# A change to a kernel

A Trainium2 kernel in raw Bass. Each change is traced through the code before it is run; then its result is given, and at the end why.

## The inputs

From the reference program:

~~~python
D_MODEL = 1024
BATCH = 1
SEQ = 2048
DEPTH = 2
CHUNK = 64
N_META = 16
Q_BLOCK = 128
N_MIXERS = 2
MLA_HEADS = 16
QK_NOPE = 64
QK_ROPE = 32
V_HEAD = 64
Q_LORA = 384
KV_LORA = 256
MLA_WIDTH = MLA_HEADS * V_HEAD
MLA_IN = Q_LORA + KV_LORA + QK_ROPE + MLA_WIDTH
ROPE_BASE = 10000.0
CONV_WIDTH = D_MODEL
CONV_K = 3
CONV_IN = 4 * CONV_WIDTH
DN_ALPHA = (2 * DEPTH) ** 0.25
DN_BETA = (8 * DEPTH) ** -0.25
N_MLA_LAYERS = (DEPTH + 1) // 2
N_CONV_LAYERS = DEPTH // 2
LN_EPS = 1e-5
RMS_EPS = 1e-6
NEG_INF = -1e30
kernel_name = 'chunked_mla_shortconv_deepnorm_trunk'
_drawn_inputs = setup_inputs
def setup_inputs(seed: int = 0) -> dict:
    key = jax.random.key(seed)
    ks = jax.random.split(key, 20)
    f32 = jnp.float32
    nrm = lambda k, shape, s: jax.random.normal(k, shape, f32) * s
    x = nrm(ks[0], (BATCH, SEQ, D_MODEL), 1.0)
    offset = jax.random.randint(ks[1], (BATCH, 1), 0, 8, dtype=jnp.int32) * CHUNK
    positions = (offset + jnp.arange(SEQ, dtype=jnp.int32)[None, :]).astype(jnp.int32)
    meta_tokens = nrm(ks[2], (N_META, D_MODEL), 1.0)
    ln_g = 1.0 + nrm(ks[3], (DEPTH, D_MODEL), 0.02)
    ln_b = nrm(ks[4], (DEPTH, D_MODEL), 0.02)
    mla_w_in = nrm(ks[5], (N_MLA_LAYERS, D_MODEL, MLA_IN), D_MODEL ** -0.5)
    mla_q_norm_g = 1.0 + nrm(ks[6], (N_MLA_LAYERS, Q_LORA), 0.02)
    mla_w_uq = nrm(ks[7], (N_MLA_LAYERS, Q_LORA, MLA_HEADS * (QK_NOPE + QK_ROPE)), Q_LORA ** -0.5)
    mla_kv_norm_g = 1.0 + nrm(ks[8], (N_MLA_LAYERS, KV_LORA), 0.02)
    mla_w_uk = nrm(ks[9], (N_MLA_LAYERS, KV_LORA, MLA_HEADS * QK_NOPE), KV_LORA ** -0.5)
    mla_w_uv = nrm(ks[10], (N_MLA_LAYERS, KV_LORA, MLA_HEADS * V_HEAD), KV_LORA ** -0.5 * DN_BETA)
    mla_w_o = nrm(ks[11], (N_MLA_LAYERS, MLA_WIDTH, D_MODEL), MLA_WIDTH ** -0.5 * DN_BETA)
    conv_w_in = nrm(ks[12], (N_CONV_LAYERS, D_MODEL, CONV_IN), D_MODEL ** -0.5)
    conv_w = nrm(ks[13], (N_CONV_LAYERS, CONV_K, CONV_WIDTH), CONV_K ** -0.5)
    conv_w_out = nrm(ks[14], (N_CONV_LAYERS, CONV_WIDTH, D_MODEL), CONV_WIDTH ** -0.5 * DN_BETA)
    return {'x': x, 'positions': positions, 'meta_tokens': meta_tokens,
            'ln_g': ln_g, 'ln_b': ln_b,
            'mla_w_in': mla_w_in, 'mla_q_norm_g': mla_q_norm_g, 'mla_w_uq': mla_w_uq,
            'mla_kv_norm_g': mla_kv_norm_g, 'mla_w_uk': mla_w_uk, 'mla_w_uv': mla_w_uv,
            'mla_w_o': mla_w_o,
            'conv_w_in': conv_w_in, 'conv_w': conv_w, 'conv_w_out': conv_w_out}
def setup_inputs(seed=0):
    import zlib
    import numpy as np
    out = dict(_drawn_inputs(seed))
    spreads = {}
    factors = {'meta_tokens': 8.0,
     'mla_w_in': 5.577,
     'mla_q_norm_g': 8.0,
     'mla_w_uq': 6.371,
     'mla_kv_norm_g': 8.0,
     'mla_w_uk': 6.791,
     'mla_w_uv': 5.574,
     'mla_w_o': 5.581}
    for name, (base, spread) in spreads.items():
        noise = np.random.default_rng([zlib.crc32(name.encode()), seed]).standard_normal(out[name].shape)
        drawn = base * np.exp(spread * noise) if base else spread * noise
        out[name] = __import__('jax').numpy.asarray(drawn.astype(out[name].dtype))
    for name, factor in factors.items():
        out[name] = (out[name] * factor).astype(out[name].dtype)
    return out
~~~

## The kernel

This version passes the check below. Parts that the changes do not touch are left out, as marked.

~~~python
import concourse.bass as bass
import numpy as np
from concourse import mybir
from collections import namedtuple
from contextlib import ExitStack
F32 = mybir.dt.float32
F32R = mybir.dt.float32r
I32 = mybir.dt.int32
ALU = mybir.AluOpType
ACT = mybir.ActivationFunctionType
AX = mybir.AxisListType.X
P = 128
D = 1024
KD = D // P
SEQ, META = 2048, 16
T = SEQ + META
PAD = P - META
TP = T + PAD
# ... lines 19 to 27 left out
HALF = 512
# ... lines 29 to 35 left out
def split_matmul(nc, out, w_hi, w_lo, x_hi, x_lo, start, stop):
    nc.tensor.matmul(out, w_hi, x_hi, start=start, stop=False)
    nc.tensor.matmul(out, w_hi, x_lo, start=False, stop=False)
    return nc.tensor.matmul(out, w_lo, x_hi, start=False, stop=stop)
# ... lines 40 to 43 left out
CA = 258
NCA = T // CA
CZ = 344
LAST_Z = 2 * NCA + T // CZ - 1
RAW_K = 6
# ... lines 49 to 72 left out
    slot, stores, after, at = [], [0] * STAGE, [], 0
    last, queries_stored = [None] * STAGE, []
# ... lines 75 to 97 left out
    last, loads, free, value = [-1] * 4, [0] * 4, [], []
# ... lines 99 to 131 left out
def stage_p(nc, own, dram):
# ... lines 133 to 136 left out
    with ExitStack() as ctx:
        sb = lambda n, s, d=F32: ctx.enter_context(nc.sbuf_tensor(n, s, d))
        sem = lambda n: ctx.enter_context(nc.semaphore(n))
# ... lines 140 to 144 left out
        banks = ctx.enter_context(nc.psum_tensor("p_banks", [P, 8, HALF], F32))
# ... lines 146 to 152 left out
        zx_raw = [by_rows(a) for a in (own.x_raw, small[:, 3 * CA:3 * CA + (KD - RAW_K) * CZ])]
        zx_hi = [by_rows(p_x[:, at:at + KD * CZ]) for at in (0, 2 * KD * CZ)]
        zx_lo = [[by_rows(a) for a in (p_x[:, KD * CZ:KD * CZ + RAW_K * CZ], p_x[:, KD * CZ + RAW_K * CZ:2 * KD * CZ])],
                 [by_rows(a) for a in (q_hi[:, 1, :], q_lo[:, 1, 0:(KD - RAW_K) * CZ])]]
        row_parts = (slice(0, RAW_K), slice(RAW_K, KD))
        uk_hi, uk_lo = region[:, 0:KKV * D], region[:, KKV * D:2 * KKV * D]
        const_in, x_in = sem("p_const_in"), sem("p_x_in")
# ... lines 160 to 162 left out
        x_hi_count = x_split_count = lambda g: g + 3 if g else 2
        w_in, w_hi_done, w_split = [sem(f"p_w_in{i}") for i in range(4)], sem("p_w_hi_done"), sem("p_w_split")
        consts_set, angle, sined = sem("p_consts_set"), sem("p_angle"), sem("p_sined")
        xh_done, x_split = sem("p_xh_done"), sem("p_x_split")
# ... lines 167 to 172 left out
        LAST_P = 2 * NCA - 1
# ... lines 174 to 205 left out
        def x_free(eng, g):
            if 2 <= g <= LAST_P:
                eng.wait_ge(proj, 3 * (g - 2) + 3)
            elif g == LAST_P + 1:
                eng.wait_ge(proj, 3 * LAST_P + 3)
            elif g == LAST_P + 2:
                eng.wait_ge(made, OUTS_OF["o", LAST_P][-1] + 1)
            elif g >= 2:
                eng.wait_ge(made, OUTS_OF["z", g - 2][-1] + 1)
        @block.sync
        def _(sp):
# ... lines 217 to 222 left out
            def load_x(g):
                sp.wait_ge(x_split, x_split_count(g - 1))
                if g <= LAST_P:
                    sp.dma_start(x_raw[:, :, :], x_a[g % NCA]).then_inc(x_in, 16)
                    return
                if g == LAST_P + 1:
                    for n in range(2):
                        sp.wait_ge(kr_out[n], 16 * (NCA // 2))
                for n in range(2):
                    sp.dma_start(zx_raw[n], x_z[g - LAST_P - 1, :, row_parts[n]]).then_inc(x_in, 16)
            def load_half(g, n):
                if g:
                    sp.wait_ge(x_split, n + 1)
# ... lines 236 to 265 left out
            load_x(2)
# ... lines 267 to 269 left out
            for kind, g in STEPS_P:
                if kind == "p":
# ... lines 272 to 275 left out
                        turn_tables(0, rot_in)
                        turn_tables(32, rot_doubled)
                    if 2 <= g < NCA:
                        store_key(g)
                    for i in range(LOADS_AT.get((kind, g), 0)):
# ... lines 281 to 288 stand in the diff
                    for n in range(2):
                        sp.wait_ge(kr_out[n], 16 * (NCA // 2))
                    for s in range(STAGE):
                        sp.wait_ge(stored[s], QUERIES_STORED[s])
                    sp.wait_ge(taken["DVE"], TAKEN[OUTS_OF["o", LAST_P][-1]])
                    sp.wait_ge(c_split, LAST_P + 1)
# ... lines 295 to 303 left out
                for n, r in enumerate(OUTS_OF[kind, g]):
# ... lines 305 to 308 left out
                    if n < LOADS_AT.get((kind, g), 0) and g != LAST_P:
                        load_piece(next_piece)
                        next_piece += 1
                if g == LAST_P:
                    load_piece(next_piece)
                    next_piece += 1
            assert next_piece == len(PIECES), next_piece
        @block.gpsimd
        def _(pool):
            nc.gpsimd.memset(means[:, 0, :], 1.0 / KVL).then_inc(consts_set, 1)
            nc.gpsimd.memset(means[:, 1, :], 1.0 / QL).then_inc(consts_set, 1)
# ... lines 320 to 333 stand in the diff
                    act.wait_ge(w_in[PIECES[i][2]], PIECE_IN[i])
                    if name == "uq":
                        act.wait_ge(made, OUTS_OF["o", NCA - 1][-1] + 1)
                    elif name == "x" and 8 <= n < 11:
                        act.wait_ge(proj, 3 * NCA)
                    elif name == "x" and n >= 11:
                        act.wait_ge(proj, 3 * (LAST_P + 1))
                    nc.scalar.activation(piece_to(i, 0), piece_raw(i), ACT.Copy).then_inc(w_hi_done, 1)
            def copies(g):
                for j in range(tiles_of(g)):
# ... lines 344 to 346 left out
                    nc.scalar.activation(craw[:, j, :], banks[:, j, 0:CA], ACT.Copy).then_inc(c_taken, 1)
# ... lines 348 to 350 left out
            def latent(g):
                act.wait_ge(normed, g + 1)
                nc.scalar.activation(latent_hi(g), craw[:, 0:tiles_of(g), :], ACT.Copy).then_inc(c_hi_done, 1)
            def take(r):
# ... lines 355 to 357 left out
                nc.scalar.activation(stage_of(r, rows), bank_of(r, rows), ACT.Silu if OUTS[r][2] == "z" else ACT.Copy,
                                     scale=SCALE if OUTS[r][2] == "q" else 1.0).then_inc(taken["ACT"], 1)
            def split_half(g, n):
                act.wait_ge(halves_in[g][n], 16)
                nc.scalar.activation(x_hi[:, g, 4 * n:4 * n + 4], x_raw[:, 4 * n:4 * n + 4, :], ACT.Copy).then_inc(xh_done, 1)
            def first_keys():
                act.wait_ge(first_in, FIRST_KEYS)
                act.wait_ge(made, OUTS_OF["o", LAST_P][-1] + 1)
                nc.scalar.activation(k_hi[:, 0, :], rot[:, :], ACT.Copy).then_inc(first_hi, 1)
                nc.scalar.activation(k_hi[64:P, 1, :], rot[64:P, :], ACT.Copy).then_inc(first_hi, 1)
            def first_queries():
                act.wait_ge(first_in, FIRST_KEYS + 48)
                nc.scalar.activation(q_hi[:, 0, :], rot[:, :], ACT.Copy).then_inc(first_hi, 1)
# ... lines 371 to 382 left out
            for kind, g in STEPS_P:
                if kind == "p":
                    if g == 0:
                        continue
                    if g == 1:
                        root(0)
                        split_x(2)
                        latent(0)
                        copies(1)
                        continue
                    if g < NCA:
                        copies(g)
                    if g < LAST_P:
                        split_x(g + 1)
# ... lines 397 to 404 stand in the diff
                    if kind == "z" and g < LAST_Z:
                        split_x(g + 1)
                    keys = g < NCA
                    if (kind, g) == ("o", 0):
# ... lines 409 to 419 left out
                        split_weights(extra[0:2])
                    for r in mine[0:1 if keys else 2]:
                        take(r)
                    if g == NCA:
# ... lines 424 to 429 stand in the diff
                        take(r)
                    if kind == "z" and g == KEYS_SPLIT:
                        first_keys()
                    if kind == "z" and g == QUERIES_SPLIT:
# ... lines 434 to 439 stand in the diff
                        latent(g + 1)
                    for r in mine[3 if keys else 6:]:
                        take(r)
                    if not keys and g > NCA:
                        split_weights(extra)
        @block.tensor
        def _(pe):
# ... lines 447 to 461 left out
            def project(g, tiles=range(3)):
                if g > 1:
                    pe.wait_ge(x_split, x_split_count(g))
                for j in tiles:
# ... lines 466 to 469 left out
                    for k in range(KD):
                        if g < 2 and j == 0 and k % 4 == 0:
                            pe.wait_ge(x_split, 2 * g + k // 4 + 1)
                        last = split_matmul(nc, banks[:, j, 0:CA], wx_hi[:, w, k * P:k * P + P], wx_lo[:, w, k * P:k * P + P],
# ... lines 474 to 477 left out
            def make(r):
# ... lines 479 to 483 left out
                if what == "k":
                    for k in range(KKV):
                        at = k * D + m * P
                        last = split_matmul(nc, bank, uk_hi[:, at:at + P], uk_lo[:, at:at + P],
                                            latent_hi(g)[:, k], latent_lo(g)[:, k], k == 0, k == KKV - 1)
                elif what == "v":
                    t0, _ = value_tiles(g)[m]
                    for k in range(KKV):
                        at = (2 * KKV + k) * D + half * HALF
                        last = split_matmul(nc, bank, value_latent(0, k, t0, rows), value_latent(1, k, t0, rows),
                                            region[:, at:at + HALF], region[:, at + KKV * D:at + KKV * D + HALF], k == 0, k == KKV - 1)
                elif what in "qr":
                    for k in range(KQ):
                        at = UQ_AT[r - OUTS_OF[kind, g][0]] + k * P
                        last = split_matmul(nc, bank, region[:, at:at + P], region[:, at + KQ * P:at + KQ * P + P],
                                            latent_hi(g)[:, k], latent_lo(g)[:, k], k == 0, k == KQ - 1)
                else:
                    w = W_SLOT[6 + m]
                    for k in range(KD):
                        last = split_matmul(nc, bank, wx_hi[:, w, k * P:k * P + P], wx_lo[:, w, k * P:k * P + P],
                                            zx_hi[g % 2][:, k], zx_lo[g % 2][k // RAW_K][:, k % RAW_K], k == 0, k == KD - 1)
                last.then_inc(made, 1)
            pe.wait_ge(consts_set, 2)
            for kind, g in STEPS_P:
# ... lines 508 to 510 left out
                if kind == "z":
                    pe.wait_ge(x_split, x_split_count(g))
                else:
                    pe.wait_ge(c_split, g + 1)
                for n, r in enumerate(OUTS_OF[kind, g]):
# ... lines 516 to 522 left out
                    if n == 1 and kind == "o" and g < LAST_P:
# ... lines 524 to 527 left out
        def _(dve):
            steps = [0]
            def then(ins):
                steps[0] += 1
                ins.then_inc(dve_step, 1)
                dve.wait_ge(dve_step, steps[0])
            def split_x(g):
                dve.wait_ge(xh_done, x_hi_count(g))
# ... lines 536 to 544 stand in the diff
                    dve.wait_ge(w_hi_done, i + 1)
                    nc.vector.tensor_tensor(piece_to(i, 1), piece_raw(i), piece_to(i, 0).bitcast(F32), ALU.subtract).then_inc(w_split, 1)
            def squares(g):
                n = tiles_of(g)
                dve.wait_ge(c_taken, copied_before(g + 1))
# ... lines 550 to 555 left out
            def rotate_key(g):
# ... lines 557 to 568 left out
                nc.vector.tensor_tensor(krs[32 * (g % 2):32 * (g % 2) + 32, :], kt[0:32, :], ksh[0:32, :], ALU.subtract).then_inc(k_sum, 1)
# ... lines 570 to 583 left out
            def latent(g):
                dve.wait_ge(c_hi_done, g + 1)
                nc.vector.tensor_tensor(latent_lo(g), craw[:, 0:tiles_of(g), :], latent_hi(g).bitcast(F32), ALU.subtract).then_inc(c_split, 1)
# ... lines 587 to 596 left out
            def split_half(g, n):
                dve.wait_ge(xh_done, 2 * g + n + 1)
                part = slice(4 * n, 4 * n + 4)
                ins = nc.vector.tensor_tensor(x_lo[:, g, part], x_raw[:, part, :], x_hi[:, g, part].bitcast(F32), ALU.subtract)
                ins.then_inc(x_split, 1)
            def first_keys():
                dve.wait_ge(first_hi, 2)
                nc.vector.tensor_tensor(k_lo[:, 0, :], rot[:, :], k_hi[:, 0, :].bitcast(F32), ALU.subtract).then_inc(first_split, 1)
                nc.vector.tensor_tensor(k_lo[64:P, 1, :], rot[64:P, :], k_hi[64:P, 1, :].bitcast(F32), ALU.subtract).then_inc(first_split, 1)
            def first_queries():
                dve.wait_ge(first_hi, 3)
                nc.vector.tensor_tensor(q_lo[:, 0, :], rot[:, :], q_hi[:, 0, :].bitcast(F32), ALU.subtract).then_inc(first_split, 1)
# ... lines 609 to 635 left out
            for kind, g in STEPS_P:
                if kind == "p":
                    if g == 0:
                        continue
                    if g == 1:
# ... lines 641 to 645 left out
                        split_x(2)
                    else:
                        if g < NCA:
                            squares(g)
                        if g < LAST_P:
                            split_x(g + 1)
# ... lines 652 to 659 stand in the diff
                        dve.wait_ge(rot_doubled, 64)
                        then(nc.vector.tensor_scalar(rot[:, :], rot[:, :], SCALE, None, ALU.mult))
                    continue
                if kind == "z":
                    if g < LAST_Z:
                        split_x(g + 1)
# ... lines 666 to 671 left out
                chain = g < LAST_P
                extra = list(PIECES_AT.get((kind, g), ()))
                if g >= NCA:
# ... lines 675 to 682 left out
                        newton(g + 1)
                    take(mine[1])
                    if chain:
                        normalise(g + 1)
# ... lines 687 to 693 stand in the diff
                if g == 0:
                    take(mine[0])
                    mean_taken(1)
                    take(mine[1])
# ... lines 698 to 732 left out
def own_memory(nc, ctx, outer, ident, meta_first, ground, big_hi, big_lo):
    sb = lambda n, s, d=F32: ctx.enter_context(nc.sbuf_tensor(n, s, d))
    sem = lambda n: outer.enter_context(nc.semaphore(n))
# ... lines 736 to 800 left out
    last = [letter for letter, late in zip(order, lagging) if late]
# ... lines 802 to 813 left out
def stage_b(nc, own, psum, dram):
# ... lines 815 to 819 left out
    with ExitStack() as ctx:
        sb = lambda n, s, d=F32: ctx.enter_context(nc.sbuf_tensor(n, s, d))
        sem = lambda n: ctx.enter_context(nc.semaphore(n))
# ... lines 823 to 849 left out
        half = lambda n: slice(64 * (n % 2), 64 * (n % 2) + 64)
# ... lines 851 to 953 left out
        def _(pool):
# ... lines 955 to 972 left out
            def split_keys(h):
# ... lines 974 to 977 left out
                nc.gpsimd.tensor_tensor(k_lo[0:64, h % 2, :], raw[0:64, :], k_hi[0:64, h % 2, :].bitcast(F32), ALU.subtract).then_inc(k_split, 1)
                pool.wait_ge(k_split, h)
            def split_queries(h):
                pool.wait_ge(raw_in, queries_loaded(h))
                hi_then(round_hi(nc, q_hi[:, h % 2, :], raw[:, :], zero))
                nc.gpsimd.tensor_tensor(q_lo[:, h % 2, :], raw[:, :], q_hi[:, h % 2, :].bitcast(F32), ALU.subtract).then_inc(q_split, 1)
                pool.wait_ge(q_split, h)
            def split_values(h):
# ... lines 986 to 990 left out
                hi_then(nc.gpsimd.tensor_tensor(v[0:META, h % 2, 0, VH:], raw_v_blocks[0:META, 0], v[0:META, h % 2, 0, 0:VH].bitcast(F32), ALU.subtract))
                nc.gpsimd.tensor_tensor(v[:, h % 2, 1:, VH:], raw_v_blocks[:, 1:], v[:, h % 2, 1:, 0:VH].bitcast(F32), ALU.subtract).then_inc(v_split, 1)
                pool.wait_ge(v_split, h)
            def split_weights(k):
                pool.wait_ge(raw_v_in, 48 * (k + 1) + 16 * (k + 1))
                hi_then(round_hi(nc, wo_hi[:, k], raw_w, zero))
                nc.gpsimd.tensor_tensor(wo_lo[:, k], raw_w, wo_hi[:, k].bitcast(F32), ALU.subtract).then_inc(wo_split, 1)
# ... lines 998 to 1011 left out
        def _(act):
            act.wait_ge(sums_set, 4)
            for letter, n in SCALAR_STEPS:
                if letter == "E":
                    if n == RING:
                        nc.scalar.activation(v[:, 0, 1:, 0:VH], raw_v_blocks[:, 1:], ACT.Copy).then_inc(first_hi, 1)
                        nc.scalar.activation(v[0:META, 0, 0, 0:VH], raw_v_blocks[0:META, 0], ACT.Copy).then_inc(first_hi, 1)
# ... lines 1019 to 1031 left out
                elif letter == "H":
                    if n == LAST_SUMS_AT:
                        act.wait_ge(r_turned, 1)
                        nc.scalar.activation(r_t, banks[0:NT + 1, 0, 0:P], ACT.Copy).then_inc(r_copied, 1)
                    if n == len(TURNED) - META_READY:
                        act.wait_ge(meta_gated_in, 16)
                        act.wait_ge(scores, PER_HEAD * (HEADS - 1))
                        nc.scalar.activation(meta_parts[0], own.meta[:, 1:META_EARLY], ACT.Copy).then_inc(meta_hi_done, 1)
                        nc.scalar.activation(meta_first[0], own.meta[:, 0], ACT.Copy).then_inc(meta_hi_done, 1)
# ... lines 1041 to 1046 left out
                    nc.scalar.activation(turned(pt_hi, g, u, nb)[:, :, tile_columns(u, j)], tb[:, n % 2, 0:nb, 0:rows], ACT.Copy).then_inc(pt_hi_done, 1)
                else:
                    w = unit_width(n)
                    act.wait_ge(pv_done, UNIT_ENDS[n] + 1)
                    nc.scalar.activation(o_b[half(n), 0:w], ob[64:P, 0:w], ACT.Copy).then_inc(o_copied, 1)
        @block.tensor
        def _(pe):
            for letter, n in TENSOR_STEPS:
                if letter == "S":
# ... lines 1056 to 1063 left out
                    split_matmul(nc, banks[0:rows, n % RING, 0:w], q_hi[:, h % 2, t0:t0 + rows], q_lo[:, h % 2, t0:t0 + rows],
# ... lines 1065 to 1107 left out
            for k in range(META_EARLY):
                hi, lo = meta_first if k == 0 else [a[:, k - 1] for a in meta_parts]
                split_matmul(nc, banks[0:META, 0], hi, lo, wo_hi[:, k, 0:HALF], wo_lo[:, k, 0:HALF], k == 0, False)
        @block.vector
        def _(dve):
# ... lines 1113 to 1117 left out
            def split_meta():
                dve.wait_ge(meta_hi_done, 2)
                nc.vector.tensor_tensor(meta_parts[1], own.meta[:, 1:META_EARLY], meta_parts[0].bitcast(F32), ALU.subtract).then_inc(meta_split, 1)
                nc.vector.tensor_tensor(meta_first[1], own.meta[:, 0], meta_first[0].bitcast(F32), ALU.subtract).then_inc(meta_split, 1)
# ... lines 1122 to 1128 left out
            for letter, n in VECTOR_STEPS:
                if letter == "M":
                    if n == RING:
                        nc.vector.memset(tb[:, :, :, :], 0.0).then_inc(tb_set, 1)
                    if n == RING + 3:
                        dve.wait_ge(first_hi, 2)
                        nc.vector.tensor_tensor(v[:, 0, 1:, VH:], raw_v_blocks[:, 1:], v[:, 0, 1:, 0:VH].bitcast(F32), ALU.subtract).then_inc(first_split, 1)
                        nc.vector.tensor_tensor(v[0:META, 0, 0, VH:], raw_v_blocks[0:META, 0], v[0:META, 0, 0, 0:VH].bitcast(F32), ALU.subtract).then_inc(first_split, 1)
# ... lines 1137 to 1152 left out
                elif letter == "L":
# ... lines 1154 to 1162 left out
                    nc.vector.tensor_tensor(lo, tb[:, n % 2, 0:nb, 0:rows], hi.bitcast(F32), ALU.subtract).then_inc(pt_split, 1)
# ... lines 1164 to 1169 left out
NTC = TP // P
# ... lines 1171 to 1182 left out
def normalise_rows(nc, then, y, stats, gb, affined):
    then(nc.vector.scalar_tensor_tensor(y, y, stats[:, 12:13], gb[0], ALU.subtract, ALU.mult))
# ... lines 1185 to 1187 left out
LAST_C = NTC - 1
WD = 344
DSTEP = 2 * WD - 2
PASSES = 3
D_AT = TP - (PASSES - 1) * DSTEP - 2 * WD
SKIP = P - D_AT - 2
PER_PASS = 2 * KD
NPAIRS = PER_PASS * PASSES
KH = KD // 2
TURNS = ((1, 0), (4, 1), (5, 0), (3, 1), (6, 0), (2, 0), (7, 0))
DORDER = [(n - back, m) for n in range(NPAIRS + 1) for m, back in TURNS if 0 <= n - back < NPAIRS]
# ... lines 1199 to 1202 left out
next_of = lambda n: n + 1 if n and n + 1 < NPAIRS else None
# ... lines 1204 to 1221 left out
TAP_AT = lambda n: (n, 4 if n == 1 else 6) if n % 2 else None
BIG_ROWS = {2: (8896, 4), 7: (11648, 7), 3: (6144, 8)}
pairs_in = lambda n: 32 * min(n // 2 + 1, KD) + 48 * max(n // 2 + 1 - KD, 0)
NTE = SEQ // P
# ... lines 1226 to 1232 stand in the diff
    return nc.tensor.matmul(out, w_lo, x_hi, start=False, stop=stop, skip_group_check=True)
def stage_cde(nc, ident, ground, big, o_out, r_out, gate_out, meta, meta_in, meta_first, banks, dram):
    x_rows, og_d, o_d, z_d, r_d, ln, h_d, h_t_d, w_conv, taps_d, s_d, g_d, w_out, ln_e, out = dram
    wo_hi, wo_lo = (big[:, n * KD * D:(n + 1) * KD * D].rearrange("p (k c) -> p k c", c=D) for n in range(2))
    with ExitStack() as ctx:
        sb = lambda n, s, d=F32: ctx.enter_context(nc.sbuf_tensor(n, s, d))
        sem = lambda n: ctx.enter_context(nc.semaphore(n))
# ... lines 1240 to 1265 left out
        e_hi, e_lo = ([part(big, at, HALF) for at in LATER_PLACES[n::2]] for n in range(2))
        e_gt_hi, e_gt_lo = (part(rows_first, n * 2 * D, 2 * D).rearrange("p (a t) -> p a t", t=D) for n in range(2))
        e_y, e_rows, e_gb = (a.rearrange("p (a c) -> p a c", c=D) for a in (part(tiles, 0, 2 * D), part(tiles, 4 * D, 2 * D), gb_all[:, :]))
        e_stats = stats[:, 0]
        e_ps = lambda par, half: banks[:, (6, 2)[par] + half]
# ... lines 1271 to 1278 left out
        wo_done, last_done, y_done, th_done, ht_done = sem("c_wo_done"), sem("c_last_done"), sem("c_y_done"), sem("c_th_done"), sem("c_ht_done")
# ... lines 1280 to 1289 left out
        e_ln_in, e_w_hi_done, e_w_split = sem("e_ln_in"), sem("e_w_hi_done"), sem("e_w_split")
        e_rows_in, e_rows_out = ([sem(f"e_{n}{i}") for i in range(2)] for n in ("rows_in", "rows_out"))
        e_gt_hi_done, e_gt_split, e_wo_done, e_y_done = sem("e_gt_hi_done"), sem("e_gt_split"), sem("e_wo_done"), sem("e_y_done")
# ... lines 1293 to 1321 left out
        def _(sp):
            def load(i):
# ... lines 1324 to 1337 left out
                if i == NTC - 2:
# ... lines 1339 to 1375 left out
            for i in range(NTC):
                if i + 3 < NTC:
                    load(i + 3)
                if i + 2 < NTC:
# ... lines 1380 to 1390 left out
            for n in range(-1, NPAIRS - 2):
# ... lines 1392 to 1427 left out
            outputs(NPAIRS // 2 - 2)
            def later_rows(i, par):
                t = i * 2 + par
                sp.wait_ge(e_y_done, t * 2 + 2)
                sp.dma_start(e_rows[:, par], h_d[bass.ds(t * P + P, P), :]).then_inc(e_rows_in[par], 16)
            def later_load(i, par):
                t = i * 2 + par
                sp.wait_ge(e_gt_split, t + 1)
# ... lines 1436 to 1450 left out
            outputs(NPAIRS // 2 - 1)
            sp.wait_ge(g_out, 16 * (NPAIRS // 2))
            with sp.Fori(1, NTE // 2) as i:
# ... lines 1454 to 1456 left out
            later_store(NTE // 2 - 1, 0)
# ... lines 1458 to 1461 left out
            sp.wait_ge(e_rows_out[0], 16 * (NTE // 2 + 1))
            sp.wait_ge(e_rows_out[1], 16 * (NTE // 2 + 2))
        @block.scalar
        def _(act):
            def gate_hi(i):
# ... lines 1467 to 1470 left out
                nc.scalar.activation(gt_hi[:, i % 2, 0:KD - 1, 0:n], gated_raw(i)[:, :, 0:n], ACT.Copy).then_inc(gt_hi_done, 1)
                act.wait_ge(gated, i + 1)
                nc.scalar.activation(gt_hi[:, i % 2, KD - 1, 0:n], last_raw(i)[:, 0:n], ACT.Copy).then_inc(gt_hi_done, 1)
# ... lines 1474 to 1477 left out
            def turn(i):
# ... lines 1479 to 1481 left out
                for half in range(2):
                    act.wait_ge(th_done, 2 * i + half + 1)
                    nc.scalar.activation(ht[:, i % 2, 4 * half:4 * half + 4, 0:n],
                                         h_ps(i, half).rearrange("p (k t) -> p k t", t=P)[:, :, 0:n], ACT.Copy).then_inc(ht_done, 1)
                act.wait_ge(ht_done, 2 * i + 2)
                act.dma_start(h_t_d[:, :, at_row(i):at_row(i) + n].rearrange("k p t -> p k t"), ht[:, i % 2, :, 0:n]).then_inc(ht_out[i % 2], 16)
            def weights_hi(n, m):
# ... lines 1489 to 1496 left out
                nc.scalar.activation(w_hi[m], w_of(n, m), ACT.Copy).then_inc(w_hi_done, 1)
            def rows_hi(p, m):
                if p:
                    act.wait_ge(made, MADE_AT[PER_PASS * p - 1, m])
                elif m == 6:
                    act.wait_ge(gt_split, 2 * NTC)
# ... lines 1503 to 1510 left out
                nc.scalar.activation(h_hi[m], h_of(m), ACT.Copy).then_inc(h_hi_done, 1)
            def copy(n, m):
# ... lines 1513 to 1518 left out
                nc.scalar.activation(u[:, i], bank(n, m), ACT.Copy).then_inc(u_copied, 1)
# ... lines 1520 to 1529 left out
            def first_tap(q):
# ... lines 1531 to 1536 left out
                nc.scalar.activation(y_d[:, q % 2], cu[:, 0:DSTEP], ACT.Copy, scale=tap(q, 0)).then_inc(tap0, 1)
            def later_hi(i, par):
                t = i * 2 + par
                act.wait_ge(e_gt_in[par], i * 16 + 16)
                act.wait_ge(e_wo_done, t * 2 + 2)
                nc.scalar.activation(e_gt_hi[:, par], later_gt[par], ACT.Copy).then_inc(e_gt_hi_done, 1)
            def later_weights_hi(piece):
                k, half = LATER_PIECES[piece]
                nc.scalar.activation(e_hi[piece], later_w[:, k, half * HALF:half * HALF + HALF], ACT.Copy).then_inc(e_w_hi_done, 1)
# ... lines 1546 to 1552 left out
            for i in range(LAST_C):
                root(i)
                if i + 2 < NTC:
# ... lines 1556 to 1568 left out
            for i, (n, m) in enumerate(DORDER):
# ... lines 1570 to 1589 left out
                if n == NPAIRS - 1 and m in SPLIT_BEHIND:
# ... lines 1591 to 1594 left out
                    for piece in SPLIT_BEHIND[m]:
                        later_weights_hi(piece)
            later_hi(0, 1)
            with act.Fori(1, NTE // 2) as i:
# ... lines 1599 to 1601 left out
            later_root(NTE // 2 - 1, 0)
            later_root(NTE // 2 - 1, 1)
        @block.tensor
        def _(pe):
            def finish_meta():
                def part(half, k, start):
                    cols = slice(half * HALF, half * HALF + HALF)
                    hi, lo = (meta_first[:, 0:META], meta_first[:, META:]) if start else (gt_hi[:, 0, k, 0:META], gt_lo[:, 0, k, 0:META])
                    return split_matmul(nc, y_ps(0, half)[0:META], hi, lo, wo_hi[:, k, cols], wo_lo[:, k, cols], start, k == KD - 1)
# ... lines 1611 to 1618 left out
            def project(i):
                n = tokens(i)[1]
                pe.wait_ge(gt_split, 2 * i + 2)
                for half in range(2):
# ... lines 1623 to 1625 left out
                    for k in range(KD):
                        last = split_matmul(nc, y_ps(i, half)[0:n], gt_hi[:, i % 2, k, 0:n], gt_lo[:, i % 2, k, 0:n],
                                            wo_hi[:, k, cols], wo_lo[:, k, cols], k == 0, k == KD - 1)
                    last.then_inc(wo_done, 1)
            def project_last(i):
                pe.wait_ge(gt_split, 2 * i + 2)
                pe.wait_ge(y_done, 2 * (i - 2) + 2)
                for k in range(KD):
                    for half in range(2):
                        cols = slice(half * HALF, half * HALF + HALF)
                        last = split_matmul(nc, y_ps(i, half), gt_hi[:, i % 2, k], gt_lo[:, i % 2, k],
# ... lines 1637 to 1640 left out
            def turn(i):
                n = tokens(i)[1]
                pe.wait_ge(affined, i + 1)
                before = i - 2 if i < LAST_C else i - 1
                for half in range(2):
                    if i >= 2:
                        pe.wait_ge(ht_done, 2 * before + half + 1)
                    for b in range(4):
# ... lines 1649 to 1654 stand in the diff
            for i in range(1, LAST_C):
                project(i)
                turn(i - LAG_C)
            project_last(LAST_C)
            for n, m in DORDER:
# ... lines 1660 to 1663 left out
                if n < 2 and m in (1, 2, 5):
# ... lines 1665 to 1667 left out
                    else:
                        pe.wait_ge(ht_done, 2 * (LAST_C - 2) + 2)
# ... lines 1670 to 1679 left out
                for k in range(KH):
                    cols = slice(k * P, k * P + P)
                    last = add_matmul(nc, bank(n, m), w_hi[m][:, cols], w_lo[m][:, cols], h_hi[m][:, k], h_lo[m][:, k],
                                      k == 0 and m in (1, 2, 5), k == KH - 1)
# ... lines 1684 to 1704 stand in the diff
            def then(ins):
                steps[0] += 1
                ins.then_inc(dve_step, 1)
                dve.wait_ge(dve_step, steps[0])
            def gate(i):
# ... lines 1710 to 1714 left out
            def gate_lo(i):
                n = tokens(i)[1]
                dve.wait_ge(gt_hi_done, 2 * i + 1)
                nc.vector.tensor_tensor(gt_lo[:, i % 2, 0:KD - 1, 0:n], gated_raw(i)[:, :, 0:n], gt_hi[:, i % 2, 0:KD - 1, 0:n].bitcast(F32), ALU.subtract).then_inc(gt_split, 1)
                dve.wait_ge(gt_hi_done, 2 * i + 2)
                nc.vector.tensor_tensor(gt_lo[:, i % 2, KD - 1, 0:n], last_raw(i)[:, 0:n], gt_hi[:, i % 2, KD - 1, 0:n].bitcast(F32), ALU.subtract).then_inc(gt_split, 1)
# ... lines 1721 to 1742 left out
            def sum_window(p, i):
# ... lines 1744 to 1752 left out
                nc.vector.tensor_tensor(to, a, b, ALU.subtract).then_inc(h_summed, 1)
            def sum_weights(n, m):
                a11, a12, a21, a22 = (w_raw[n % 2][:, g, k] for g in range(2) for k in range(2))
                s1, s2, s3, s4 = (w_sum[sum_buffer(n)][:, i] for i in range(4))
                to, a, b, op = {5: (s1, a21, a22, ALU.add), 6: (s2, s1, a11, ALU.subtract), 7: (s3, a11, a21, ALU.subtract), 3: (s4, a12, s2, ALU.subtract)}[m]
# ... lines 1758 to 1768 left out
            def weights_lo(n, m):
                dve.wait_ge(w_hi_done, W_AT[n, m])
                nc.vector.tensor_tensor(w_lo[m], w_of(n, m), w_hi[m].bitcast(F32), ALU.subtract).then_inc(w_split, 1)
            def rows_lo(p, m):
                dve.wait_ge(h_hi_done, 7 * p + FIRST_USE.index(m) + 1)
                nc.vector.tensor_tensor(h_lo[m], h_of(m), h_hi[m].bitcast(F32), ALU.subtract).then_inc(h_split, 1)
            def make_c11(n):
                dve.wait_ge(made, MADE_AT[n, 2])
                dve.wait_ge(u_copied, 3 * n + 1)
                if n == 1:
                    dve.wait_ge(rows_out[LAST_C % 3], all_stored[LAST_C % 3])
                    dve.wait_ge(th_done, 2 * NTC)
# ... lines 1781 to 1806 left out
            def gate_out_of(q):
                to = y_d[:, q % 2]
                dve.wait_ge(c12, 2 * q + 2)
                nc.vector.tensor_tensor(to, to, gate_b[:, 2:], ALU.mult).then_inc(d_gated, 1)
                dve.wait_ge(d_gated, q + 1)
                dve.wait_ge(silued, 2 * q + 2)
                nc.vector.tensor_tensor(to, to, s[:, 2:], ALU.mult).then_inc(g_made, 1)
            def later_lo(i, par):
                dve.wait_ge(e_gt_hi_done, i * 2 + (par + 1))
                nc.vector.tensor_tensor(e_gt_lo[:, par], later_gt[par], e_gt_hi[:, par].bitcast(F32), ALU.subtract).then_inc(e_gt_split, 1)
            def later_weights_lo(piece):
                k, half = LATER_PIECES[piece]
                dve.wait_ge(e_w_hi_done, piece + 1)
                nc.vector.tensor_tensor(e_lo[piece], later_w[:, k, half * HALF:half * HALF + HALF], e_hi[piece].bitcast(F32), ALU.subtract).then_inc(e_w_split, 1)
            def later_norm(i, par, last=False):
# ... lines 1822 to 1829 left out
                for half in range(2):
                    cols = slice(half * HALF, half * HALF + HALF)
                    dve.wait_ge(e_wo_done, t * 2 + (half + 5))
                    nc.vector.scalar_tensor_tensor(e_y[:, par, cols], e_rows[:, par, cols], ALPHA, e_ps(par, half), ALU.mult, ALU.add).then_inc(e_y_done, 1)
                    dve.wait_ge(e_y_done, t * 2 + (half + 5))
# ... lines 1835 to 1848 left out
            for i in range(LAST_C):
                if i + 2 < NTC:
# ... lines 1851 to 1853 left out
                if i + 2 < NTC:
# ... lines 1855 to 1865 left out
            weights_lo(0, 2)
            rows_lo(0, 7)
            dve.wait_ge(taps_in, 16)
            for i, (n, m) in enumerate(DORDER):
                if (n, m) == (2, 1):
# ... lines 1871 to 1877 stand in the diff
                if m == 3:
                    make_c12(n)
                    if n % 2 == 0:
                        make_cu(n, 1)
                if m == 2 and n != 1:
# ... lines 1883 to 1898 left out
                    sum_weights(n + 1, SUM_PART_AT[m])
                p, at = n // PER_PASS, n % PER_PASS
                if m == 2 and 5 <= at < 9 and p + 1 < PASSES:
                    sum_window(p + 1, at - 5)
                if i in ROWS_AT:
# ... lines 1904 to 1916 stand in the diff
                for par in range(2):
                    later_norm(i, par)
                    later_lo(i + 1, par)
            later_norm(NTE // 2 - 1, 0)
            later_norm(NTE // 2 - 1, 1, last=True)
# ... lines 1922 to 1931 left out
    half = np.power(f32(10000.0), -np.arange(0, ROPE, 2, dtype=f32) / f32(ROPE))
# ... lines 1933 to 1958 left out
def program(nc, ins, out):
# ... lines 1960 to 1966 left out
    with ExitStack() as ctx:
# ... lines 1968 to 1970 left out
        with ExitStack() as early:
            big = early.enter_context(nc.sbuf_tensor("big", [P, 2 * KD * D], F32R))
            big_hi, big_lo = (big[:, n * KD * D:(n + 1) * KD * D].rearrange("p (k c) -> p k c", c=D) for n in range(2))
            with ExitStack() as inner:
                own = own_memory(nc, inner, ctx, ident, meta_first, ground, big_hi, big_lo)
                stage_p(nc, own, [ins[n] for n in ("x_a", "x_z", "w_x", "w_uk", "w_uv", "w_uq", "pos", "constants", "ident")] + [k_d, kr_d, v_d, queries, z_d, sines_d])
                banks = ctx.enter_context(nc.psum_tensor("banks", [P, 8, HALF], F32))
# ... lines 1978 to 1990 left out
~~~

## The check

Each version is built for the chip and then run in the instruction-level simulator with its race detector on. The run must end, and the outputs must be finite and agree with the reference within bounds. A version can fail by a data race, a semaphore race, a deadlock, NaN or inf, wrong values, a read of memory that it has not written, or a refusal by the build. The simulator fills memory that was never written with NaN and refuses most reads of bytes that still belong to an earlier tile.

## Change 1, to the kernel above

~~~diff
--- before.py
+++ after.py
@@ -281,8 +281,10 @@
                         load_piece(next_piece)
                         next_piece += 1
                     continue
-                if kind == "o" and g < LAST_P:
+                if kind == "o" and g < LAST_P - 1:
                     load_x(g + 3)
+                if kind == "z" and g == LAST_P + 1:
+                    load_x(g + 1)
                 if kind == "z" and g + 2 <= LAST_Z:
                     load_x(g + 2)
                 if kind == "z" and g == KEYS_IN:
@@ -320,14 +322,18 @@
         @block.scalar
         def _(act):
             def split_x(g):
-                act.wait_ge(x_in, 16 * (g - 1) if g <= LAST_P else 16 * (LAST_P - 1) + 32 * (g - LAST_P))
-                x_free(act, g)
                 if g <= LAST_P:
+                    act.wait_ge(x_in, 16 * (g - 1))
+                    x_free(act, g)
                     nc.scalar.activation(x_hi[:, g % 2], x_raw[:, :, :], ACT.Copy).then_inc(xh_done, 1)
                     return
-                for n in range(2):
-                    last = nc.scalar.activation(zx_hi[g % 2][:, row_parts[n]], zx_raw[n], ACT.Copy)
-                last.then_inc(xh_done, 1)
+                split_rows(g, 0)
+                split_rows(g, 1).then_inc(xh_done, 1)
+            def split_rows(g, n):
+                if n == 0:
+                    act.wait_ge(x_in, 16 * (LAST_P - 1) + 32 * (g - LAST_P))
+                    x_free(act, g)
+                return nc.scalar.activation(zx_hi[g % 2][:, row_parts[n]], zx_raw[n], ACT.Copy)
             def split_weights(pieces):
                 for name, n in pieces:
                     i = PIECE[name, n]
@@ -397,8 +403,6 @@
                     split_weights(PIECES_AT.get((kind, g), ()))
                     if g >= NCA:
                         copies(g)
-                    if g == LAST_P:
-                        split_x(g + 1)
                 else:
                     mine = [r for r in OUTS_OF[kind, g] if TAKER[r] == "ACT"]
                     extra = list(PIECES_AT.get((kind, g), ()))
@@ -424,6 +428,8 @@
                         split_weights(extra[2:4])
                     if kind == "o" and g < LAST_P:
                         root(g + 1)
+                    if kind == "o" and g == LAST_P:
+                        split_rows(g + 1, 0)
                     if g == NCA:
                         split_weights(extra[4:])
                     for r in mine[1 if keys else 2:3 if keys else 4]:
@@ -434,6 +440,8 @@
                         first_queries()
                     if keys:
                         split_weights(extra)
+                    if kind == "o" and g == LAST_P:
+                        split_rows(g + 1, 1).then_inc(xh_done, 1)
                     for r in mine[3 if keys else 4:3 if keys else 6]:
                         take(r)
                     if kind == "o" and g < LAST_P:
@@ -536,9 +544,11 @@
                 if g <= LAST_P:
                     nc.vector.tensor_tensor(x_lo[:, g % 2], x_raw[:, :, :], x_hi[:, g % 2].bitcast(F32), ALU.subtract).then_inc(x_split, 1)
                     return
-                for n in range(2):
-                    last = nc.vector.tensor_tensor(zx_lo[g % 2][n], zx_raw[n], zx_hi[g % 2][:, row_parts[n]].bitcast(F32), ALU.subtract)
-                last.then_inc(x_split, 1)
+                split_rows(g, 0)
+                split_rows(g, 1).then_inc(x_split, 1)
+            def split_rows(g, n):
+                dve.wait_ge(xh_done, x_hi_count(g))
+                return nc.vector.tensor_tensor(zx_lo[g % 2][n], zx_raw[n], zx_hi[g % 2][:, row_parts[n]].bitcast(F32), ALU.subtract)
             def split_weights(pieces):
                 for name, n in pieces:
                     i = PIECE[name, n]
@@ -652,8 +662,6 @@
                         split_weights(PIECES_AT.get((kind, g), ()))
                         if g >= NCA:
                             squares(g)
-                        if g == LAST_P:
-                            split_x(g + 1)
                     if 2 <= g < NCA:
                         rotate_key(g)
                     if g == NCA:
@@ -687,7 +695,11 @@
                     take(mine[2])
                     if chain:
                         latent(g + 1)
+                    if g == LAST_P:
+                        split_rows(g + 1, 0)
                     take(mine[3])
+                    if g == LAST_P:
+                        split_rows(g + 1, 1).then_inc(x_split, 1)
                     if g > NCA:
                         split_weights(extra)
                     continue
@@ -1226,7 +1238,8 @@
 LATER_PLACES = [14848, 15360, 15872, 0, 512, 1024, 1536, 2048, 2560, 3072, 3584, 9216, 9728, 10240, 10752, 4096, 4608, 11264, 11776, 12288, 12800,
           13312, 13824, 14336, 5120, 5632, 6144, 6656, 7168, 7680, 8192, 8704]
 LATER_PIECES = [(k, half) for half in range(2) for k in range(KD)]
-SPLIT_BEHIND = {5: range(0, 3), 6: range(3, 4), 2: range(4, 7), 7: range(7, 10), 4: range(10, 12), 3: range(12, 16)}
+SPLIT_BEHIND = {5: range(0, 3), 6: range(3, 4), 2: range(4, 7), 7: range(7, 12), 4: range(12, 13), 3: range(13, 16)}
+LATER_BEHIND = {7: range(0, 4), 4: range(4, KD - 1)}
 def add_matmul(nc, out, w_hi, w_lo, x_hi, x_lo, start, stop):
     nc.tensor.matmul(out, w_hi, x_hi, start=start, stop=False, skip_group_check=True)
     nc.tensor.matmul(out, w_hi, x_lo, start=False, stop=False, skip_group_check=True)
@@ -1649,6 +1662,10 @@
                         k = half * 4 + b
                         last = nc.tensor.transpose(h_ps(i, half)[:, b * P:b * P + n], y[i % 3][0:n, k * P:k * P + P], ident[0:n, 0:n])
                     last.then_inc(th_done, 1)
+            def later_product(par, half, k):
+                piece = half * KD + k
+                return split_matmul(nc, e_ps(par, half), e_gt_hi[:, par, k * P:k * P + P], e_gt_lo[:, par, k * P:k * P + P],
+                                    e_hi[piece], e_lo[piece], k == 0, k == KD - 1)
             for free, n in ((e_gt_split, 2), (e_wo_done, 4), (e_y_done, 4)):
                 pe.sem_inc(free, n)
             finish_meta()
@@ -1684,21 +1701,31 @@
                 last.then_inc(made, 1)
                 if (n, m) == TURN_16:
                     turn(LAST_C)
+                if n == NPAIRS - 1 and m in LATER_BEHIND:
+                    if m == 7:
+                        pe.wait_ge(ht_done, 2 * NTC)
+                        pe.wait_ge(e_gt_split, 3)
+                    for k in LATER_BEHIND[m]:
+                        pe.wait_ge(e_w_split, k + 1)
+                        later_product(0, 0, k)
+            for half in range(2):
+                for k in range(0 if half else KD - 1, KD):
+                    pe.wait_ge(e_w_split, half * KD + k + 1)
+                    last = later_product(0, half, k)
+                last.then_inc(e_wo_done, 1)
             pe.wait_ge(cu_made, NPAIRS - 1)
             pe.wait_ge(c12, NPAIRS - 1)
-            pe.wait_ge(ht_done, 2 * NTC)
-            with pe.Fori(0, NTE // 2) as i:
-                for par in range(2):
-                    t = i * 2 + par
-                    pe.wait_ge(e_gt_split, t + 3)
-                    for half in range(2):
-                        pe.wait_ge(e_y_done, t * 2 + (half + 1))
-                        for k in range(KD):
-                            piece = half * KD + k
-                            pe.wait_ge(e_w_split, piece + 1)
-                            last = split_matmul(nc, e_ps(par, half), e_gt_hi[:, par, k * P:k * P + P], e_gt_lo[:, par, k * P:k * P + P],
-                                                e_hi[piece], e_lo[piece], k == 0, k == KD - 1)
-                        last.then_inc(e_wo_done, 1)
+            def later_project(t, par):
+                pe.wait_ge(e_gt_split, t + 3)
+                for half in range(2):
+                    pe.wait_ge(e_y_done, t * 2 + (half + 1))
+                    for k in range(KD):
+                        last = later_product(par, half, k)
+                    last.then_inc(e_wo_done, 1)
+            with pe.Fori(0, NTE // 2 - 1) as i:
+                for odd in range(2):
+                    later_project(i * 2 + (odd + 1), 1 - odd)
+            later_project(NTE - 1, 1)
         @block.vector
         def _(dve):
             steps = [0]
@@ -1871,7 +1898,7 @@
                     make_c11(1)
                 if m == 1 and n:
                     make_c22(n - 1)
-                if m == 4 and n == NPAIRS - 1:
+                if m == 7 and n == NPAIRS - 1:
                     make_c22(n)
                 if m == 4 and n % 2 == 0:
                     make_cu(n, 0)
@@ -1904,13 +1931,13 @@
                     rows_lo(*ROWS_AT[i])
                 if (n, m) == TAP_AT(n):
                     convolve(n // 2)
-                if m == 3 and n % 2:
-                    gate_out_of(n // 2)
                 if n == NPAIRS - 1 and m in SPLIT_BEHIND:
                     if m == 5:
                         later_lo(0, 0)
                     for piece in SPLIT_BEHIND[m]:
                         later_weights_lo(piece)
+                if m == 3 and n % 2:
+                    gate_out_of(n // 2)
             later_lo(0, 1)
             dve.wait_ge(e_ln_in, 16)
             with dve.Fori(0, NTE // 2 - 1) as i:
~~~

### Trace

1. Diff, in order:
 - Sync, stage P: `load_x(17)` moves from step ("o", 14) to ("z", 16); touches `x_in`, `x_split`, `zx_raw`.
 - Scalar `split_x`: z case goes through `split_rows(g, n)`; same waits, same single `xh_done` increment.
 - Scalar p 15: `split_x(16)` removed. Scalar o 15: `split_rows(16, 0)` and later `split_rows(16, 1).then_inc(xh_done, 1)` added.
 - Vector: same factoring; removal at p 15; two halves around `take(mine[3])` in o 15, `x_split` on the second.
 - `SPLIT_BEHIND`: pieces 10, 11 move from m=4 to m=7, piece 12 from m=3 to m=4. `LATER_BEHIND` new.
 - Tensor: `later_product`; token tile 0 half 0 started inside the last D products; tile 0 finished before the `cu_made` and `c12` waits; loop covers tiles 1..14, tile 15 trails. Banks 6, 7 (par 0) and 2, 3 (par 1).
 - Vector: `make_c22(47)` moves from (47,4) to (47,7); `gate_out_of` goes after the splits.

2. Constants. NCA = 2064/258 = 8, LAST_P = 15, LAST_Z = 16+6-1 = 21. `x_split_count(16)` = 19 and `x_hi_count(16)` = 19. `xh_done` receives 4 halves, 14 whole splits for g = 2..15 (18), then one: 19. `x_split` counts alike. There is one increment per new path, so no double count.

3. x_in. Loads 2..15 give 224, load 16 gives 256; `16 * (LAST_P - 1) + 32 * (g - LAST_P)` at g=16 is 224+32 = 256. Load 16 is still issued at o 13 (`g < LAST_P - 1` admits 13). At z 16, load 17 then load 18 follow, to 288 and 320. No g is loaded twice: o 14 issues nothing, z 16 issues 17 and 18, z 17 issues 19.

4. Would sync stall at z 16? `load_x(17)` waits `x_split` 19, which the vector engine gives in o 15. `load_x(18)` waits 20, from `split_x(17)` at z 16, whose scalar wait is `x_in` 288, satisfied by load 17. The z 16 stores lie behind both loads, yet both splits are issued at the head of z 16 on scalar and vector. Keeping load 17 at o 14 would have blocked the o 14 stores; the diff removes that.

5. Can o 15 lock up? Vector stops after `take(mine[2])` for `xh_done` 19; scalar gives it after `mine[2:4]`. Scalar's fourth take needs its bank made and its staging slot free. `TAKER` is not printed. The slices give scalar takes 0:2, 2:4, 4:6, 6:, against four on vector, so the third vector take lies about level with the fourth to sixth scalar take. Scalar's fourth take therefore does not plausibly need vector's fourth. The printed lines show no cycle.

6. Lifetime of the bytes. Raw 16 sits in `own.x_raw` and `small[:, 774:1462]` through o 15; formerly raw 17 occupied the same bytes there. Split 16 writes `p_x[:, 0:5504]`, guarded by `proj` 48 in `x_free(act, 16)`, with vector behind `xh_done`. The later write cannot meet an earlier reader. The reader is z 16, which waits `x_split` 19. Only the second scalar half signals the first; the scalar queue is strict FIFO and the takes between them do not change that. Load 17 overwrites raw only after 19, which follows both vector reads.

7. D order. `DORDER` ends (47,1), (46,4), (47,5), (46,3), (47,6), (47,2), (47,7), (47,4), (47,3). `SPLIT_BEHIND` gives 0-2 at m=5, 3 at 6, 4-6 at 2, 7-11 at 7, 12 at 4, 13-15 at 3: sixteen pieces in counter order.

8. Do moved pieces overwrite live operands? Pieces 10 and 11 use 12800..14847. `BIG_ROWS` puts rows of m=7 from 11648; with 4·344·2 = 2752 columns they end at 14400, so these bytes are dead once (47,7) is made. Piece 12 uses 5120..6143. Placement is left out, but the printed places fit 1024-column weights in first-use order 1, 5, 6, 2, 7, 4: piece 7's low part at 4096 comes behind m=7, piece 4's at 3072 behind m=2. That gives 5120 to m=4, behind which piece 12 now stands. The waits at lines 1591 to 1594 are not printed; this is an inference.

9. Products behind m=7. `pe.wait_ge(e_gt_split, 3)`: the seed is 2 and `later_lo(0, 0)` at m=5 makes 3. k = 0..3 needs `e_w_split` 1..4, pieces from m=5 and 6. At m=4, k = 4..6 needs 5..7, from m=2. None requires a product that comes later on the tensor queue. `last.then_inc(made, 1)` precedes the waits, so anything waiting on (47,7) proceeds.

10. Is bank 6 free while D still runs? The `cu_made` and `c12` waits no longer precede par 0. `bank(n, m)` is left out. Evidence: three accumulation starts per n (m in 1, 2, 5), doubled, give six banks. `turn(LAST_C)` uses `before = i - 1`, so turns 15 and 16 share a pair, and it runs amid D. Of `ht_done`, D's first uses wait for no more than 30, the turn of tile 14, so the pair of turns 15 and 16 is outside D. `ht_done` 34 frees that pair and is now waited on before the first par 0 product. This fits banks 6 and 7; the D waits then remain before banks 2 and 3.

11. Accumulation. Tile 0 half 0 starts at k=0, runs 0-3, 4-6, then 7 after the loop, stop at `KD - 1`. D starts occurring meanwhile would clear bits only in their own bank, and none remains after (47,7): 4 and 3 are not in (1, 2, 5). Half 1 waits `e_w_split` 9..16 and uses bank 7.

12. Loop counts. `e_wo_done` is 4 seeded plus 2 = 6 after tile 0; vector expects 5 and 6. Fori 0..6 gives tiles 1,2 … 13,14, with par 1 for odd and 0 for even; tile 15 follows. Tile 1 waits `e_gt_split` 4, met by `later_lo(0, 1)`. Tile 2 waits `e_y_done` 5 and 6, which tile 0's norm gives. Dropping `e_w_split` from the loop is covered by the wait for 16 before it. Tile 0's dropped `e_y_done` wait was 1 and 2 against a seed of 4.

13. Vector moves. `make_c22(n-1)` normally runs at (n,1), directly after (n-1,7); running it at (47,7) needs the same product. Its body is left out. Being earlier can only help (47,4). `gate_out_of(23)` after the splits waits `c12` 48, given by `make_c12(47)` earlier in that iteration; sync's final outputs merely wait longer. The pieces before it need scalar work that nothing printed ties to `g_made`.

14. Forecast. Every printed count closes. The riskiest new access is the early product into bank 6; `pe.wait_ge(ht_done, 2 * NTC)` closes it if the bank map is as inferred. Next is piece 12 at 5120. A fault there would be a data race, but the printed evidence points to a pass.

Verdict before the run: it passes the check (chance of passing: 80 in 100).

### Result

The version passed the check. It also gave the right result on a Trainium2 chip.

## Why change 1 passed

A near version deadlocked:

~~~text
DeadlockException: Deadlock detected!
simulate(): machine quiescent with 41 timeline(s) still parked — deadlock:
  core 0 I-1404: parked on SemWait { wait: SyncWait { sync_type: semaphore, id: 104, ant_name: Some("stored4"), wait_mode: sem_ge_imm, wait_value: Some(464), wait_reg: None }, receive_overhead_ns: 8 }
  core 0 I-4465: parked on SemWait { wait: SyncWait { sync_type: semaphore, id: 150, ant_name: Some("p_taken_act"), wait_mode: sem_ge_imm, wait_value: Some(119), wait_reg: None }, receive_overhead_ns: 29 }
~~~

From that version to this one:

~~~diff
--- before.py
+++ after.py
@@ -282,6 +282,8 @@
                         next_piece += 1
                     continue
-                if kind == "o" and g < LAST_P:
+                if kind == "o" and g < LAST_P - 1:
                     load_x(g + 3)
+                if kind == "z" and g == LAST_P + 1:
+                    load_x(g + 1)
                 if kind == "z" and g + 2 <= LAST_Z:
                     load_x(g + 2)
~~~

The weak place is the sync queue, because `load_x(g)` blocks on `sp.wait_ge(x_split, x_split_count(g - 1))` ahead of that step's stores.

In the passing kernel `split_x(g + 1)` at p 15 brought `x_split` to 19 without waiting for any o 15 take, so `load_x(17)` could stand at ("o", 14). The change moves that split into o 15, behind several takes on both engines. A take needs a free staging slot, and the sync queue's stores free those slots.

With `if kind == "o" and g < LAST_P:` kept, sync waits at o 14 for `x_split` 19 before its o 14 stores. Vector waits for `xh_done` 19, and scalar must first finish its earlier takes. The near run fits this stall: I-1404 is parked on `stored4` at 464, which is 29 stores, and I-4465 on `p_taken_act` at 119. The message names neither engine. Likely the first is a take wanting its slot and the second waits for scalar takes.

`g < LAST_P - 1` with `if kind == "z" and g == LAST_P + 1:` puts `load_x(17)` behind the o 14 and o 15 stores, just ahead of `load_x(18)`. Then `x_split` 19 needs no store queued behind the wait. The rule comes from the code: a queue must not wait for something that depends on its own later instructions.

The trace in hindsight. Step 4 decided it: "Keeping load 17 at o 14 would have blocked the o 14 stores", the near version's deadlock. Step 14 ranked bank 6 and piece 12 as riskiest instead.

Step 8 overreaches in "so these bytes are dead": its row range ends at 14400, while piece 11 reaches 14847, so 14400 to 14847 was not covered by that argument.

Steps 5, 8, 10 and 13 rested on left-out lines: `TAKER`, the weight places, `bank(n, m)` and the body of `make_c22`. The pass in the simulator settles the stall doubt of step 5 and shows no race in the accesses of steps 8, 10 and 13; the chip run shows a right result only.

To carry over. When a split that signals a load's wait moves to a later step, check that the load does not block, on its queue, stores that free the slots of takes now ahead of that split.
